# A change to a kernel

A Trainium2 kernel in raw Bass. Each change is traced through the code before it is run; then its result is given, and at the end why.

## The inputs

From the reference program:

~~~python
D_MODEL = 1024
BATCH = 1
SEQ = 1024
DEPTH = 1
EPS = 1e-6
D_CONV = D_MODEL // 2
CONV_K = 3
HEAD_DIM = 64
N_HEADS = (D_MODEL // 2) // HEAD_DIM
N_KV_HEADS = 2
GQA_GROUP = N_HEADS // N_KV_HEADS
D_ATTN = N_HEADS * HEAD_DIM
D_KV = N_KV_HEADS * HEAD_DIM
WINDOW = 128
BLK = 128
D_MIX = D_CONV + D_ATTN
D_IN_PROJ = 3 * D_CONV + D_ATTN + 2 * D_KV
N_EXPERTS = 64
TOP_K = 8
N_GROUPS = 8
TOPK_GROUPS = 4
D_EXPERT = D_MODEL // 4
ROUTED_SCALE = 2.5
MOE_BLK = 128
kernel_name = "hymba_conv_swa_sink_alibi_moe_block"
_drawn_inputs = setup_inputs
def setup_inputs(seed: int = 0) -> dict:
    key = jax.random.key(seed)
    ks = jax.random.split(key, 20)
    f32 = jnp.float32
    nrm = lambda k, shape, scale: jax.random.normal(k, shape, f32) * scale
    gain = lambda k, shape: 1.0 + 0.02 * jax.random.normal(k, shape, f32)
    L = DEPTH
    return {
        "x": jax.random.normal(ks[0], (BATCH, SEQ, D_MODEL), f32),
        "mix_norm_w": gain(ks[1], (L, D_MODEL)),
        "w_in": nrm(ks[2], (L, D_MODEL, D_IN_PROJ), D_MODEL ** -0.5),
        "conv_w": nrm(ks[3], (L, CONV_K, D_CONV), CONV_K ** -0.5),
        "q_norm_w": gain(ks[4], (L, HEAD_DIM)),
        "k_norm_w": gain(ks[5], (L, HEAD_DIM)),
        "sinks": nrm(ks[6], (L, N_HEADS), 0.5),
        "conv_out_norm_w": gain(ks[7], (L, D_CONV)),
        "attn_out_norm_w": gain(ks[8], (L, D_ATTN)),
        "w_out": nrm(ks[9], (L, D_MIX, D_MODEL), D_MIX ** -0.5),
        "ffn_norm_w": gain(ks[10], (L, D_MODEL)),
        "w_router": nrm(ks[11], (L, D_MODEL, N_EXPERTS), D_MODEL ** -0.5),
        "router_bias": nrm(ks[12], (L, N_EXPERTS), 0.01),
        "w_exp_gate": nrm(ks[13], (L, N_EXPERTS, D_MODEL, D_EXPERT), D_MODEL ** -0.5),
        "w_exp_up": nrm(ks[14], (L, N_EXPERTS, D_MODEL, D_EXPERT), D_MODEL ** -0.5),
        "w_exp_down": nrm(ks[15], (L, N_EXPERTS, D_EXPERT, D_MODEL), D_EXPERT ** -0.5),
        "w_sh_gate": nrm(ks[16], (L, D_MODEL, D_EXPERT), D_MODEL ** -0.5),
        "w_sh_up": nrm(ks[17], (L, D_MODEL, D_EXPERT), D_MODEL ** -0.5),
        "w_sh_down": nrm(ks[18], (L, D_EXPERT, D_MODEL), D_EXPERT ** -0.5),
    }
def setup_inputs(seed=0):
    import zlib
    import numpy as np
    out = dict(_drawn_inputs(seed))
    spreads = {}
    factors = {}
    for name, (base, spread) in spreads.items():
        noise = np.random.default_rng([zlib.crc32(name.encode()), seed]).standard_normal(out[name].shape)
        drawn = base * np.exp(spread * noise) if base else spread * noise
        out[name] = __import__('jax').numpy.asarray(drawn.astype(out[name].dtype))
    for name, factor in factors.items():
        out[name] = (out[name] * factor).astype(out[name].dtype)
    return out
~~~

## The kernel

This version passes the check below. Parts that the changes do not touch are left out, as marked.

~~~python
from contextlib import ExitStack
import concourse.bass as bass
from concourse import mybir
F32 = mybir.dt.float32
BF16 = mybir.dt.bfloat16
I32 = mybir.dt.int32
ALU = mybir.AluOpType
ACT = mybir.ActivationFunctionType
AX = mybir.AxisListType
P = 128
EPS = 1e-6
BIG = 1e30
# ... lines 13 to 15 left out
        self.t, self.par, self.buf, self.use = t, t % 2, (t + 1) % 3, t // 3 + 1
        self.rows = slice(t * P, (t + 1) * P)
def hymba_moe(nc, x, mix_norm_w, w_in, conv_w, q_norm_w, k_norm_w, sinks, conv_out_norm_w, attn_out_norm_w,
              w_out, ffn_norm_w, w_router, router_bias, w_exp_gate, w_exp_up, w_exp_down, w_sh_gate, w_sh_up,
              w_sh_down, out):
    S, D = x.shape[1], x.shape[2]
# ... lines 22 to 29 left out
    NE = w_router.shape[2]
    FE = w_exp_gate.shape[3]
    NG, TOPG, TOPK = 8, 4, 8
    EG = NE // NG
    NT = S // P
    KT = D // P
    FT = FE // P
    assert NT == 8 and KT == 8 and NKV == 2 and DC == DA == 512 and FT == 2
    HB = P // 2
    QUAD = 32
    JMAX = S * TOPK // P + NE // 2
    JT = JMAX + 6
    MIN_JOBS = S * TOPK // P
    ROW = S + HB
    NSLOT = 4
    NSH = NT - 3
    NLATE = NT - NSH
    MERGES = (NSH + 1) // 2
    LATE_SLOT = (NE + 1) % NSLOT
    LATE_LOADS = (NE - NSLOT) // NSLOT + 2
    SLOTW = 3 * KT * FE
    x2, out2 = x[0], out[0]
    mixw_d, convw_d = mix_norm_w[0], conv_w[0]
    with ExitStack() as ctx:
        def sb(name, shape, dt=F32):
            return ctx.enter_context(nc.sbuf_tensor(name, shape, dt))
        def sem(name):
            return ctx.enter_context(nc.semaphore(name))
# ... lines 58 to 62 left out
        psP = ctx.enter_context(nc.psum_tensor("psP", [P, 2, 512], F32))
        psT = ctx.enter_context(nc.psum_tensor("psT", [P, 8, 128], F32))
        psW = ctx.enter_context(nc.psum_tensor("psW", [P, 4, 512], F32))
        WIN = KT * DIN
        wts = sb("wts", [P, WIN + KT * D])
        w_in_sb = wts[:, 0:WIN].rearrange("p (k n) -> p k n", k=KT)
        w_out_sb = wts[:, WIN:WIN + KT * D].rearrange("p (k n) -> p k n", k=KT)
        assert WIN == 3 * SLOTW and KT * D >= SLOTW
        ident = sb("ident", [P, P])
# ... lines 72 to 88 left out
        one_col = sb("one_col", [P, 1])
# ... lines 90 to 120 left out
        dsq = qn = sb("dsq", [P, DA])
# ... lines 122 to 145 left out
        tabT = sb("tabT", [P, P + HB, 2])
        tabR = sb("tabR", [P, 2, P])
        jobrow = sb("jobrow", [JMAX, 6])
        jobrow_i = sb("jobrow_i", [JMAX, 2], I32)
        nb2 = sb("nb2", [NE, 2], BF16)
        at[0] = 0
        GUW = KT * FE
# ... lines 153 to 155 left out
        gu1, gu0 = (cut(2 * GUW).rearrange("p (m n) -> p m n", m=2) for _ in range(2))
        hT = [cut(FE).rearrange("p (f n) -> p f n", f=FT) for _ in range(2)]
        base = cut(2 * NE)
        tab_i = cut(JT)[0:HB, :].bitcast(I32)
        tab_w = cut(JT)
        tabB_i = cut(JT)[0:HB, :].bitcast(I32)
        gu_b = [gu0.rearrange("p m (k f) -> p m k f", k=KT), gu1.rearrange("p m (k f) -> p m k f", k=KT)]
        dn_b = wts[:, NSLOT * SLOTW:NSLOT * SLOTW + FT * D]
        sg, hh = dsq[:, 0:FE], dsq[:, FE:2 * FE]
# ... lines 165 to 173 left out
        ring_i = sb("ring_i", [P, JT + 1], I32)
        ringB_i = sb("ringB_i", [P, JT], I32)
        jend_f = bi.bitcast(I32)
        jend_i = sb("jend_i", [P, NE], I32)
        n_jobs = sb("n_jobs", [P, 15], I32)
# ... lines 179 to 183 left out
        sidx = [sb(f"sidx{b}", [HB, 2], I32) for b in range(2)]
# ... lines 185 to 246 left out
        s_gu = sem("gu")
        s_silu = sem("silu")
        s_h_ready = sem("h_ready")
        s_th = sem("th")
        s_hT_ready = sem("hT_ready")
        s_down = sem("down")
# ... lines 253 to 263 left out
        s_gu_copy = sem("gu_copy")
# ... lines 265 to 271 left out
        gu_ld = [sem(f"gu_ld{b}") for b in range(NSLOT)]
        dn_ld = [sem(f"dn_ld{b}") for b in range(NSLOT)]
# ... lines 274 to 288 left out
        def side(j):
            return (NSH - j) % 2
        def k_bank(T):
            return 1 - side(0) if T.t == NT - 1 else (NGR * T.t + NGR - 1) % 2
# ... lines 293 to 298 left out
        def pair_counts(eng, c):
            return (eng.value_load(n_jobs[0:1, 3 + c:4 + c], min_val=MIN_JOBS // 2 - c, max_val=JMAX // 2),
                    eng.value_load(n_jobs[0:1, 6 + c:7 + c], min_val=MIN_JOBS // 4 - c, max_val=JMAX // 4))
        def routed_jobs(eng, c, jobs, counts=None):
            pairs, full = counts or pair_counts(eng, c)
            with eng.Fori(0, full) as i:
                jobs(i * 2, (0, 1))
                jobs(i * 2 + 1, (0, 1))
            two = eng.alloc_register(f"two_{c}")
            eng.reg_load(two, n_jobs[0:1, 9 + c:10 + c])
            with eng.If_ne(two, 0):
                jobs(full * 2, (0, 1))
            one = eng.alloc_register(f"one_{c}")
            eng.reg_load(one, n_jobs[0:1, 12 + c:13 + c])
            with eng.If_ne(one, 0):
                jobs(pairs, (0,))
            return one
# ... lines 316 to 321 left out
        def _(sp):
# ... lines 323 to 367 left out
            def load_gu(slot, gate, up):
                w = wts[:, slot * SLOTW:slot * SLOTW + 2 * GUW]
                sp.dma_start(w[:, 0:GUW], gate.rearrange("(p k) f -> p (k f)", k=KT)).then_inc(gu_ld[slot], 16)
                sp.dma_start(w[:, GUW:2 * GUW], up.rearrange("(p k) f -> p (k f)", k=KT)).then_inc(gu_ld[slot], 16)
            def load_dn(slot, down):
                w = wts[:, slot * SLOTW + 2 * GUW:(slot + 1) * SLOTW]
                sp.dma_start(w, down.rearrange("(p k) f -> p (k f)", k=FT)).then_inc(dn_ld[slot], 16)
# ... lines 375 to 380 left out
            def shared_out(j):
                sp.wait_ge(s_y_ready, j + 1)
                sp.dma_start(out2[j * P:(j + 1) * P, :], ysb[:, side(j)]).then_inc(sh_st[side(j)], 16)
# ... lines 384 to 414 left out
            def expert(w, e):
                return w[0, bass.ds(e, 1)].rearrange("a k f -> (a k) f")
            sp.wait_ge(s_down, NSH)
# ... lines 418 to 420 left out
            with sp.Fori(0, (NE - NSLOT) // NSLOT) as i:
                for k in range(NSLOT):
                    e = i * NSLOT + NSLOT + k
                    slot = (k + 1) % NSLOT
                    ended_at = sp.value_load(jend_i[0:1, bass.ds(e - NSLOT, 1)], min_val=0, max_val=JMAX)
                    sp.wait_ge(s_gu, ended_at + NSH)
                    load_gu(slot, expert(w_exp_gate, e), expert(w_exp_up, e))
                    sp.wait_ge(s_down, ended_at + NSH)
                    load_dn(slot, expert(w_exp_down, e))
            ended_at = sp.value_load(jend_i[0:1, NE - NSLOT:NE - NSLOT + 1], min_val=0, max_val=JMAX)
            sp.wait_ge(s_gu, ended_at + NSH)
            load_gu(LATE_SLOT, w_sh_gate[0], w_sh_up[0])
            sp.wait_ge(s_down, ended_at + NSH)
            load_dn(LATE_SLOT, w_sh_down[0])
            n = sp.value_load(n_jobs[0:1, 0:1], min_val=MIN_JOBS, max_val=JMAX)
# ... lines 436 to 438 left out
            sp.wait_ge(s_gu_copy, n)
# ... lines 440 to 454 left out
        def _(pool):
# ... lines 456 to 460 left out
            nc.gpsimd.memset(ident[:, :], 0.0).then_inc(s_const_pool, 1)
            pool.wait_ge(s_const_pool, 2)
            nc.gpsimd.affine_select(out=ident[:, :], in_=ident[:, :], compare_op=ALU.not_equal, fill=1.0, base=0,
# ... lines 464 to 514 left out
            def scatter_slots(t):
# ... lines 516 to 518 left out
                for j in range(8):
# ... lines 520 to 522 left out
                    pool.indirect_dma_start(out=table[:, :],
                                            out_offset=bass.IndirectOffsetOnAxis(ap=slot_i[:, n:n + 1], axis=0),
# ... lines 525 to 552 left out
            for b in range(2):
                pool.indirect_dma_start(out=tabT[0:JMAX, b * HB:(b + 1) * HB, :].rearrange("p j c -> p (j c)"),
                                        out_offset=None, in_=table.rearrange("(r j) c -> r (j c)", j=HB),
                                        in_offset=bass.IndirectOffsetOnAxis(ap=jobrow_i[:, b:b + 1], axis=0),
                                        bounds_check=NE * ROW // HB - 1, oob_is_err=False).then_inc(s_jobs_ld, 16)
            xn_halves = xn_dram.rearrange("s (h n) -> (s h) n", h=2)
            def gather(j, par, copies):
                pool.wait_ge(s_xT_ready, j - (NSH + 1))
                nc.gpsimd.tensor_copy(gidx[:, 2 * par:2 * par + 2], rows_i[:, bass.ds((j - NSH) * 2, 2)]).then_inc(s_idx_cp, 1)
                pool.wait_ge(s_idx_cp, copies + 1)
                carry(pool)
                for g in range(2):
                    pool.indirect_dma_start(out=xg[:, par, g], out_offset=None, in_=xn_halves,
                                            in_offset=bass.IndirectOffsetOnAxis(ap=gidx[:, 2 * par + g:2 * par + g + 1], axis=0),
                                            bounds_check=2 * S - 1, oob_is_err=False).then_inc(g_ld[par], 16)
            def first_gather(r):
                if r >= 2:
                    pool.wait_ge(s_xT_ready, r - 1)
                for g in range(2):
                    pool.indirect_dma_start(out=xg[:, r % 2, g], out_offset=None, in_=xn_halves,
                                            in_offset=bass.IndirectOffsetOnAxis(ap=rows_i[:, 2 * r + g:2 * r + g + 1], axis=0),
                                            bounds_check=2 * S - 1, oob_is_err=False).then_inc(g_ld[r % 2], 16)
            def scatter(j, par, copies):
                nc.gpsimd.tensor_copy(sidx[0][:, par:par + 1], tab_i[0:HB, bass.ds(j - NSH, 1)]).then_inc(s_idx_cp, 1)
                nc.gpsimd.tensor_copy(sidx[1][:, par:par + 1], tabB_i[:, bass.ds(j - NSH, 1)]).then_inc(s_idx_cp, 1)
# ... lines 578 to 581 left out
                for b in range(2):
                    r = slice(b * HB, (b + 1) * HB)
                    pool.wait_ge(s_added[b], (j - NSH) * 16)
                    carry(pool)
                    pool.indirect_dma_start(out=(out2, x1_dram)[b][:, :],
                                            out_offset=bass.IndirectOffsetOnAxis(ap=sidx[b][:, par:par + 1], axis=0),
# ... lines 588 to 598 left out
            def jobs(i, ks):
                for k in ks:
# ... lines 601 to 603 left out
            one = routed_jobs(pool, 2, jobs)
            n_less_4 = pool.value_load(n_jobs[0:1, 2:3], min_val=MIN_JOBS - 4, max_val=JMAX - 4)
            def last_jobs(par):
                for m in range(4):
                    scatter(n_less_4 + (NSH + m), (par + m) % 2, n_less_4 * 3 + (2 * m))
            with pool.If_ne(one, 0):
                last_jobs(1)
            with pool.If_eq(one, 0):
                last_jobs(0)
            n = pool.value_load(n_jobs[0:1, 0:1], min_val=MIN_JOBS, max_val=JMAX)
# ... lines 614 to 622 left out
        def _(pe):
            def mm(out_, lhsT, rhs, start, stop):
                return nc.tensor.matmul(out_, lhsT, rhs, start=start, stop=stop)
            def t_x(T):
# ... lines 627 to 629 left out
                for k in range(KT):
                    i = nc.tensor.transpose(psT[:, k, :], x_sb[:, T.buf, k * P:(k + 1) * P], ident[:, :])
                i.then_inc(s_tx, 1)
            def project(T, g, ks=range(KT)):
                _, c0, n = GROUPS[g]
                bank = (NGR * T.t + g) % 2
                if 0 in ks:
# ... lines 637 to 640 left out
                for k in ks:
                    i = mm(psP[:, bank, 0:n], uT[:, k, :], w_in_sb[:, k, c0:c0 + n], k == 0, k == KT - 1)
                if KT - 1 in ks:
                    i.then_inc(s_proj, 1)
            def t_qk(T):
                pe.wait_ge(s_qk_norm, (T.t + 1) * 8)
                for hp in range(HP):
                    nc.tensor.transpose(psW[:, 0, hp * P:(hp + 1) * P], qn[:, hp * P:(hp + 1) * P], ident[:, :])
                nc.tensor.transpose(psP[:, k_bank(T), 2 * P:3 * P], kn[:, :], ident[:, :]).then_inc(s_tqk, 1)
            def scores(T):
# ... lines 651 to 655 left out
                for hp in range(HP):
                    for half in range(0 if T.t else 1, 2):
                        for kv in range(NKV):
# ... lines 659 to 661 left out
                            i = mm(o, qT[r, hp, :], kT[r, T.par if half else 1 - T.par, :], True, True)
                i.then_inc(s_scores, 1)
            def t_p(T, first, part=None):
                pe.wait_ge(s_exps, (T.t + 1) * 9 if part is None else T.t * 9 + (part + 1) * HP)
                for h in range(NH) if part is None else range(part * HP, (part + 1) * HP):
                    for half in range(1 if first else 0, 2):
                        n = h * 2 + half
                        i = nc.tensor.transpose(psW[:, n // 4, (n % 4) * P:(n % 4 + 1) * P],
                                                s_sb[:, h, half * P:(half + 1) * P], ident[:, :])
                i.then_inc(s_pt_half if part == 0 else s_pt, 1)
            def p_v(T, first, part=None):
# ... lines 673 to 676 left out
                for h in range(NH) if part is None else range(part * HP, (part + 1) * HP):
                    v = slice(DKV + (h // HP) * HD, DKV + (h // HP + 1) * HD)
                    o = psW[:, 0, h * HD:(h + 1) * HD]
                    if not first:
                        mm(o, pT[:, 2 * h, :], kv_sb[:, 1 - T.par, v], True, False)
                    i = mm(o, pT[:, 2 * h + 1, :], kv_sb[:, T.par, v], first, True)
                if part != 0:
                    i.then_inc(s_pv, 1)
            def t_y(T):
# ... lines 686 to 691 left out
                for k in range(KT):
                    i = nc.tensor.transpose(psT[:, k, :], ys[:, k * P:(k + 1) * P], ident[:, :])
                i.then_inc(s_ty, 1)
            def out_project(T, n):
                if n == 0:
                    pe.wait_ge(s_yT_ready, T.t + 1)
                for k in range(KT):
                    i = mm(psW[:, 2 + n, :], yT[:, k, :], w_out_sb[:, k, n * 512:(n + 1) * 512], k == 0, k == KT - 1)
                if n == 1:
                    i.then_inc(s_outproj, 1)
                elif T.t == NT - 1:
                    i.then_inc(s_out_half, 1)
            def t_xn(T):
                pe.wait_ge(s_xn_ready, (T.t + 1) * 3)
                for k in range(KT):
                    i = nc.tensor.transpose(psT[:, k, :], xn.rearrange("t (p k) -> t k p", k=KT)[:, k], ident[:, :])
                i.then_inc(s_txn, 1)
            def router(T):
                pe.wait_ge(s_xnT_ready, T.t + 1)
                for k in range(KT):
                    i = mm(psW[:, 1, 0:NE], xnT[:, k, :], wr[:, k, :], k == 0, k == KT - 1)
                i.then_inc(s_logits, 1)
            def position(T):
                pe.wait_ge(s_route, (T.t + 1) * N_RT)
                mm(psW[:, 1, 0:NE], ones_bf[:, :], msum[:, T.t, :], True, False)
                mm(psW[:, 1, 0:NE], tri_bf[:, :], m_all[:, T.t, :], False, False)
                mm(psW[:, 1, 0:NE], ones_bf[:, :], eo_bf[:, :], False, True).then_inc(s_position, 1)
            def step(T, N, NN, B):
# ... lines 720 to 731 left out
                elif N:
# ... lines 733 to 751 left out
                if first:
                    pe.wait_ge(s_wout_ld, 16)
                out_project(T, 0)
                if N:
                    t_qk(N)
                if B:
                    position(B)
# ... lines 759 to 770 stand in the diff
                    i = mm(psP[:, t % 2, :].rearrange("p (m f) -> p m f", m=2), buf[:, k, :], w[:, :, k, :], k == 0,
                           k == KT - 1)
                if KT - 1 in ks:
                    i.then_inc(s_gu, 1)
            def t_h_late(j, t):
                pe.wait_ge(s_h_ready, j + (t + 1))
                for f in range(FT):
                    i = nc.tensor.transpose(psP[:, t % 2, f * P:(f + 1) * P], hh[:, f * P:(f + 1) * P], ident[:, :])
                i.then_inc(s_th, 1)
            def down_late(j, t):
                pe.wait_ge(s_hT_ready, j + (t + 1))
# ... lines 782 to 785 left out
                for n in range(2):
                    for f in range(FT):
                        o = LATE_SLOT * SLOTW + 2 * GUW + f * D + n * 512
                        i = mm(psW[:, late_bank(t) + n, :], hT[(t + 1) % 2][:, f, :], wts[:, o:o + 512], f == 0, f == FT - 1)
                i.then_inc(s_down, 1)
            def gate_up(j, ks=range(KT)):
                buf, ld = shared_place(j)
                if 0 in ks:
                    pe.wait_ge(ld, 16)
                    if j >= 2:
                        pe.wait_ge(s_hT_ready, j - 1)
                w = wts[:, 0:2 * GUW].rearrange("p (m k f) -> p m k f", m=2, k=KT)
                for k in ks:
                    i = mm(psP[:, side(j), :].rearrange("p (m f) -> p m f", m=2), buf[:, k, :], w[:, :, k, :], k == 0,
                           k == KT - 1)
                if KT - 1 in ks:
# ... lines 802 to 808 stand in the diff
                    mm(psP[0:HB, par, :].rearrange("p (m f) -> p m f", m=2), xT[par][:, k, 0:HB], w[:, :, k, :], k == 0,
                       k == KT - 1)
# ... lines 811 to 820 stand in the diff
                    pe.wait_ge(s_hT_ready, j + 1)
                    pe.wait_ge(dn_ld[0], 16)
                    if j == NSH - 2:
                        pe.wait_ge(s_tab, 5)
                        pe.wait_ge(s_post_pe, 6)
                    elif j >= 1:
                        pe.wait_ge(s_y_ready, j)
                for n in ns:
                    for f in range(FT):
                        o = 2 * GUW + f * D + n * 512
# ... lines 831 to 846 stand in the diff
            for g in range(NGR):
                pe.wait_ge(win_ld[g], 16)
                project(tiles[0], g)
            t_x(tiles[1])
            pe.wait_ge(s_const_ld, 16 * N_CONST)
            front(step)
            pe.wait_ge(s_proj_out, NT * NGR)
            pe.wait_ge(gu_ld[0], 32)
            gate_up(0, range(0, 2))
            scores(TL)
            gate_up(0, range(2, KT))
            gate_up(1, range(0, 2))
            t_xn(TB)
            t_p(TL, False, 0)
            gate_up(1, range(2, 3))
            t_p(TL, False, 1)
            p_v(TL, False, 0)
# ... lines 864 to 870 stand in the diff
            position(TB)
            out_project(TL, 1)
            gate_up(1, range(6, KT))
            gate_up(2, range(0, 4))
            t_xn(TL)
# ... lines 876 to 882 stand in the diff
            gate_up(3, range(0, 1))
            pe.wait_ge(s_pos_ready, NT)
            mm(psW[0:NE, 1, 0:1], msum[:, NT, :], ones_bf[:, 0:1], True, True).then_inc(s_pre_pe, 1)
            gate_up(3, range(1, 4))
            pe.wait_ge(s_post, 4)
            mm(psW[:, 0, 0:2 * NE], nb_row[:, :], upper_bf[:, :], True, True)
            mm(psW[0:NE, 0, 2 * NE:2 * NE + 1], upper_bf[:, NE:2 * NE], nb2[:, 1:2], True, True) \
                .then_inc(s_post_pe, 1)
            gate_up(3, range(4, KT))
            pe.wait_ge(s_post, 6)
# ... lines 893 to 899 stand in the diff
            counts = pair_counts(pe, 1)
            gate_up(4, range(4, KT))
            pe.wait_ge(s_jobs_ld, 32)
            pe.wait_ge(s_tab_rep, 2)
            pe.wait_ge(s_post_pe, 6)
            pe.wait_ge(s_jobrow, 4)
            for g in range(2):
                nc.tensor.transpose(psT[:, g, :], tabR[:, g, :], ident[:, :])
# ... lines 908 to 916 stand in the diff
                    r = i * 2 + k
# ... lines 918 to 925 stand in the diff
                for m in range(2):
# ... lines 927 to 947 stand in the diff
        @block.scalar
        def _(act):
            A = nc.scalar.activation
            def x_square(T):
                act.wait_ge(x_ld[T.buf], T.use * 16)
                A(junk[:, :], x_sb[:, T.buf], ACT.Square, accum_out=st_x[:, 0:1]).then_inc(s_x_sq, 1)
            def read_group(T, g):
# ... lines 955 to 974 left out
                A(dst, psP[:, bank, 0:n], ACT.Copy, scale=st_x[:, 2:3]).then_inc(s_proj_out, 1)
            def read_qk(T):
# ... lines 977 to 979 left out
                A(qT.rearrange("p h n -> p (h n)"), psW[:, 0, :], ACT.Copy, scale=qw[:, 0:1]).then_inc(s_qkT, 1)
                A(kT[:, T.par, :], psP[:, k_bank(T), 2 * P:3 * P], ACT.Copy, scale=kw[:, 0:1]).then_inc(s_qkT, 1)
            def exps(T, first):
                a = P if first else 0
                act.wait_ge(s_soft, (T.t + 1) * 5)
                for h in range(NH):
                    A(s_sb[:, h, a:2 * P], s_sb[:, h, a:2 * P], ACT.Exp, bias=st_s[:, 2, h:h + 1],
                      accum_out=st_s[:, 4, h:h + 1]).then_inc(s_exps, 1)
                A(st_s[:, 5, :], st_s[:, 3, :], ACT.Exp).then_inc(s_exps, 1)
            def read_p(T, first):
                act.wait_ge(s_pt, T.t + 1)
                if first:
                    act.wait_ge(s_init_st, 32)
                    act.wait_ge(s_const_dve, CD + 3 + NH)
                    A(pT[:, :, :].rearrange("p (h a) k -> p h a k", a=2)[:, :, 1, :],
                      psW[:, :, :].rearrange("p b (a c k) -> p (b a) c k", a=2, c=2)[:, :, 1, :], ACT.Copy) \
                        .then_inc(s_pT_ready, 1)
                else:
                    act.wait_ge(s_pv, T.t)
                    A(pT.rearrange("p h k -> p (h k)"), psW[:, :, :].rearrange("p b n -> p (b n)"), ACT.Copy) \
                        .then_inc(s_pT_ready, 1)
            def y_conv_square(T):
                act.wait_ge(s_conv, (T.t + 1) * 6)
                A(junk[:, 0:DC], y_conv, ACT.Square, accum_out=st_y[:, 0, 0:1]).then_inc(s_yc_sq, 1)
            def y_conv_scale(T):
                act.wait_ge(s_yc_rms, (T.t + 1) * 2)
                A(y_conv, y_conv, ACT.Copy, scale=st_y[:, 2, 0:1]).then_inc(s_yc_scaled, 1)
            def y_attn_square(T):
                act.wait_ge(s_o_norm, (T.t + 1) * 3)
                A(junk[:, DC:2 * DC], y_attn, ACT.Square, accum_out=st_y[:, 0, 1:2]).then_inc(s_ya_sq, 1)
            def y_attn_scale(T):
                act.wait_ge(s_ya_rms, (T.t + 1) * 2)
                A(y_attn, y_attn, ACT.Copy, scale=st_y[:, 2, 1:2]).then_inc(s_ya_scaled, 1)
            def x1_square(T):
                act.wait_ge(s_x1_ready, T.t + 1)
                A(junk[:, :], x_sb[:, T.buf], ACT.Square, accum_out=st_n[:, 0:1]).then_inc(s_x1_sq, 1)
            def read_xn(T):
                act.wait_ge(s_txn, T.t + 1)
                act.wait_ge(s_outproj, T.t + 1)
                A(xnT, psT[:, :, :], ACT.Copy).then_inc(s_xnT_ready, 1)
            def sigmoid(T):
                act.wait_ge(s_logits, T.t + 1)
                act.wait_ge(s_yT_ready, T.t + 1)
                A(sc[:, :], psW[:, 1, 0:NE], ACT.Sigmoid).then_inc(s_sigm, 1)
# ... lines 1024 to 1057 left out
            x_square(tiles[1])
            act.wait_ge(s_const_ld, 16 * N_CONST)
            read_qk(tiles[0])
            front(step)
            def silu(j, par):
                act.wait_ge(s_gu, j + 1)
                if not (isinstance(j, int) and j == 0):
                    act.wait_ge(s_h_ready, j)
# ... lines 1066 to 1078 stand in the diff
                    for b in range(2):
                        act.wait_ge(sh_st[b], 16 * ((NSH + b) // 2))
                else:
# ... lines 1082 to 1094 stand in the diff
            act.wait_ge(s_pt, NT)
            act.wait_ge(s_pv, NT - 1)
            A(pT[:, NH:2 * NH, :].rearrange("p h k -> p (h k)"), psW[:, 2:4, :].rearrange("p b n -> p (b n)"),
              ACT.Copy).then_inc(s_pT_ready, 1)
            act.wait_ge(s_tqk, NT)
            silu(0, side(0))
            y_attn_square(TL)
            y_attn_scale(TL)
            read_h(0)
# ... lines 1104 to 1106 left out
            silu(1, side(1))
            read_xn(TL)
            sigmoid(TL)
            read_h(1)
            silu(2, side(2))
            for j in range(3, NSH):
                silu(j, side(j))
                read_h(j - 1)
                if j == 3:
                    act.wait_ge(dn_ld[0], 16)
                    A(dn_b, wts[:, 2 * GUW:2 * GUW + FT * D], ACT.Copy).then_inc(s_dn_copy, 1)
            read_h(NSH - 1)
# ... lines 1119 to 1146 stand in the diff
            V = nc.vector
            def mean_eps(tmp, src, n, sem_):
                V.tensor_scalar(tmp, src, 1.0 / n, EPS, ALU.mult, ALU.add).then_inc(sem_, 1)
            def constants():
                dve.wait_ge(s_const_pool, 15)
                V.memset(one_col[:, :], 1.0).then_inc(s_const_dve, 1)
                V.memset(eq[:, :, :], 0.0).then_inc(s_const_dve, 1)
                for q in range(P // QUAD):
                    i = V.memset(half_col[q * QUAD:(q + 1) * QUAD, :], float(q % 2))
# ... lines 1156 to 1406 left out
            y_conv_rms(tiles[0])
            def turn_x(j, par, nth):
                dve.wait_ge(g_ld[par], nth * 32)
                dve.wait_ge(s_gu, j - 1)
                for b in range(2):
                    rows = xg[b * HB:(b + 1) * HB, par].rearrange("t g (u i k) -> t u g k i", u=2, k=KT)
                    for u in range(2):
# ... lines 1414 to 1427 stand in the diff
                for g in range(2):
                    toks = tabT[:, 0:P, 0].rearrange("j (b g t) -> j b g t", b=2, g=2)[:, :, g, :].unsqueeze(2)
                    V.tensor_copy(tabR[:, g, :].rearrange("j (b h t) -> j b h t", b=2, h=2), bc(toks, [P, 2, 2, QUAD])) \
                     .then_inc(s_tab_rep, 1)
            def read_tab():
                dve.wait_ge(s_tab_t, 1)
                for g in range(2):
                    V.scalar_tensor_tensor(out=rows_i.rearrange("p (j g) -> p g j", g=2)[:, g], in0=psT[:, g, 0:JT],
                                           scalar=2.0, in1=bc(half_col[:, 0:1], [P, JT]), op0=ALU.mult, op1=ALU.add) \
                     .then_inc(s_tab, 1)
                V.tensor_copy(tab_i, psW[0:HB, 1, 0:JT]).then_inc(s_tab, 1)
                V.tensor_copy(tab_w, psW[:, 1, P:P + JT]).then_inc(s_tab, 1)
                V.tensor_copy(tabB_i, psW[0:HB, 1, 2 * P:2 * P + JT]).then_inc(s_tab, 1)
            def read_shared(j, par):
                dve.wait_ge(s_down, j + 1)
# ... lines 1443 to 1446 left out
            def loaded_gu(e):
                for sl in range(NSLOT):
                    loads = (e + (NSLOT - sl)) // NSLOT
                    dve.wait_ge(gu_ld[sl], (loads + (1 >> loads)) * 32)
            def copy_gu(r, par):
                e = dve.value_load(ringB_i[0:1, bass.ds(r, 1)], min_val=1, max_val=NE)
                loaded_gu(e)
                V.tensor_copy(gu_b[par].rearrange("p m k f -> p m (k f)"),
                              wts[:, bass.ds((e % NSLOT) * SLOTW, 2 * GUW)].rearrange("p (m n) -> p m n", m=2)) \
                 .then_inc(s_gu_copy, 1)
# ... lines 1457 to 1465 left out
            o_norm(TL)
            h_mul(0, side(0), one_col[:, 0:1])
            y_attn_rms(TL)
            read_yT(TL)
            route(TB)
            read_pos(TB)
            slots(TB)
# ... lines 1473 to 1479 stand in the diff
            dve.wait_ge(s_pre_pe, 1)
            V.tensor_scalar(cnt_i[:, 0:1], psW[0:NE, 1, 0:1], 1.0, float(HB - 1), ALU.max, ALU.add).then_inc(s_post, 1)
            dve.wait_ge(s_post, 1)
            V.tensor_scalar(cnt_i[:, 1:2], cnt_i[:, 0:1], 6, None, ALU.arith_shift_right).then_inc(s_post, 1)
            dve.wait_ge(s_post, 2)
# ... lines 1485 to 1491 stand in the diff
            dve.wait_ge(x1_st[1], 8 * NT)
            dve.wait_ge(s_post_pe, 1)
            V.tensor_copy(jend_col[:, :], psW[0:NE, 0, 2 * NE:2 * NE + 1]).then_inc(s_post, 1)
            dve.wait_ge(s_post, 5)
            V.tensor_scalar(ended[:, :], iota_j[:, :], jend_col[:, 0:1], None, ALU.is_ge).then_inc(s_post, 1)
            V.tensor_copy(base, psW[:, 0, 0:2 * NE]).then_inc(s_post, 1)
            V.memset(ring_i[:, 0:1], 0).then_inc(s_post, 1)
# ... lines 1499 to 1503 left out
            V.tensor_copy(jobrow[:, 0:4], psW[0:JMAX, 1, 256:260]).then_inc(s_jobrow_pe, 1)
            dve.wait_ge(s_jobrow_pe, 1)
            for b in range(2):
                V.scalar_tensor_tensor(out=jobrow[:, 4 + b:5 + b], in0=jobrow[:, 2 * b:2 * b + 1],
                                       scalar=float(ROW // HB), in1=iota_p[0:JMAX, b:b + 1], op0=ALU.mult,
# ... lines 1509 to 1513 left out
            V.tensor_scalar(ring_i[:, 1:JT + 1], psW[:, 1, 0:JT], 1.0, float(NE), ALU.add, ALU.min) \
             .then_inc(s_post_pe, 1)
            V.tensor_scalar(ringB_i[:, :], psW[:, 1, JT:2 * JT], 1.0, float(NE), ALU.add, ALU.min) \
             .then_inc(s_post_pe, 1)
            dve.wait_ge(s_post_pe, 4)
            V.tensor_scalar(n_jobs[:, 0:1], jend_i[:, NE - 1:NE], 0.0, None, ALU.add).then_inc(s_post_pe, 1)
            dve.wait_ge(s_post_pe, 6)
            V.tensor_scalar(n_jobs[:, 1:2], n_jobs[:, 0:1], -2.0, None, ALU.add).then_inc(s_post, 1)
            V.tensor_scalar(n_jobs[:, 2:3], n_jobs[:, 0:1], -4.0, None, ALU.add).then_inc(s_post, 1)
            dve.wait_ge(s_post, 11)
            V.tensor_scalar(n_jobs[:, 3:6], n_jobs[:, 0:3], 1, None, ALU.arith_shift_right).then_inc(s_n_jobs, 1)
            V.tensor_scalar(n_jobs[:, 6:9], n_jobs[:, 0:3], 2, None, ALU.arith_shift_right).then_inc(s_n_jobs, 1)
            dve.wait_ge(s_n_jobs, 2)
            V.scalar_tensor_tensor(out=n_jobs[:, 9:12], in0=n_jobs[:, 6:9], scalar=-2.0, in1=n_jobs[:, 3:6],
                                   op0=ALU.mult, op1=ALU.add).then_inc(s_n_jobs, 1)
# ... lines 1529 to 1542 stand in the diff
            turn_x(NSH + 1, 1, 1)
            dve.wait_ge(s_xn_st, 32 * NT)
# ... lines 1545 to 1566 stand in the diff
                last_jobs(0)
            def late_out(t):
                dve.wait_ge(ab_ld[t], 32)
                V.tensor_tensor(ab[:, t, 0], ab[:, t, 0], ab[:, t, 1], ALU.add).then_inc(s_ab, 1)
                dve.wait_ge(s_ab, t + 1)
                dve.wait_ge(s_down, less_2 + (NSH + 3 + t))
# ... lines 1573 to 1579 stand in the diff
            dve.wait_ge(ab_ld[t], 32)
            for c in range(2):
                cols = slice(c * 512, (c + 1) * 512)
                V.tensor_tensor(ab[:, t, 0, cols], ab[:, t, 0, cols], ab[:, t, 1, cols], ALU.add).then_inc(s_ab, 1)
                dve.wait_ge(s_ab, NLATE + c)
                dve.wait_ge(s_down, less_2 + (NSH + 3 + t))
                V.tensor_tensor(ab[:, t, 1, cols], psW[:, late_bank(t) + c, :], ab[:, t, 0, cols], ALU.add) \
# ... lines 1587 to 1607 left out
~~~

## The check

Each version is built for the chip and then run in the instruction-level simulator with its race detector on. The run must end, and the outputs must be finite and agree with the reference within bounds. A version can fail by a data race, a semaphore race, a deadlock, NaN or inf, wrong values, a read of memory that it has not written, or a refusal by the build. The simulator fills memory that was never written with NaN and refuses most reads of bytes that still belong to an earlier tile. The race detector takes semaphore waits and drains, with what follows from them, as order. Queue order serves between TensorE's matmuls and transposes, except in the row-tile case below; on another engine it does not order a compute instruction's write after an earlier compute instruction's read, whatever the distance. It also counts as data races, when nothing orders them, two engines on one PSUM bank and 32-partition quadrant, reads included; two matmuls from different row tiles of one tiling mode into one bank and quadrant; and two Pool instructions in which different Q7 cores both read or both write the same 16 partitions, the cores being counted from each operand's start partition. A wait on an engine's compute instruction covers its earlier compute instructions. Most reads of SBUF or PSUM bytes last written under another tensor's name are refused, padding included.

## Change 1, to the kernel above

~~~diff
--- before.py
+++ after.py
@@ -759,12 +759,14 @@
                 if NN:
                     t_x(NN)
                 out_project(T, 1)
-            def gate_up_late(t, ks):
+            def gate_up_late(n, t, ks):
                 buf, ld = shared_place(NSH + t)
                 if 0 in ks:
                     pe.wait_ge(ld, 16)
                     pe.wait_ge(gu_ld[LATE_SLOT], 32 * LATE_LOADS)
-                    if t >= 2:
+                    if t == 0:
+                        pe.wait_ge(s_h_ready, n + NSH)
+                    elif t >= 2:
                         pe.wait_ge(s_hT_ready, n + (NSH + t - 1))
                 w = wts[:, LATE_SLOT * SLOTW:LATE_SLOT * SLOTW + 2 * GUW].rearrange("p (m k f) -> p m k f", m=2, k=KT)
                 for k in ks:
@@ -802,7 +804,7 @@
                     i.then_inc(s_gu, 1)
             def gate_up_halves(j, par, w0):
                 pe.wait_ge(s_xT_ready, j - (NSH - 1))
-                pe.wait_ge(s_hT_ready, j - 1)
+                pe.wait_ge(s_h_ready, j - 1)
                 pe.wait_ge(s_gu_copy, j - (NSH - 1))
                 w = wts[:, bass.ds(w0, 2 * GUW)].rearrange("p (m k f) -> p m k f", m=2, k=KT)
                 for k in range(KT):
@@ -811,10 +813,10 @@
                     i = mm(psP[HB:P, par, :].rearrange("p (m f) -> p m f", m=2), xT[par][:, k, HB:P], gu_b[par][:, :, k, :],
                            k == 0, k == KT - 1)
                 i.then_inc(s_gu, 1)
-            def t_h(j, to):
+            def t_h(j):
                 pe.wait_ge(s_h_ready, j + 1)
                 for f in range(FT):
-                    i = nc.tensor.transpose(to[:, f * P:(f + 1) * P], hh[:, f * P:(f + 1) * P], ident[:, :])
+                    i = nc.tensor.transpose(psP[:, side(j), f * P:(f + 1) * P], hh[:, f * P:(f + 1) * P], ident[:, :])
                 i.then_inc(s_th, 1)
             def down(j, ns=(0, 1)):
                 if 0 in ns:
@@ -831,16 +833,16 @@
                         i = mm(psW[:, shared_bank(j) + n, :], hT[1 - side(j)][:, f, :], wts[:, o:o + 512], f == 0, f == FT - 1)
                 if 1 in ns:
                     i.then_inc(s_down, 1)
-            def down_halves(j, w0):
+            def down_halves(j, par, w0):
                 pe.wait_ge(s_hT_ready, j + 1)
                 pe.wait_ge(s_y_ready, j)
                 pe.wait_ge(s_dn_copy, j - (NSH - 2))
                 for n in range(2):
                     for f in range(FT):
                         o = f * D + n * 512
-                        mm(psW[0:HB, 2 + n, :], hT[0][:, f, 0:HB], wts[:, bass.ds(w0 + (2 * GUW + o), 512)], f == 0,
+                        mm(psW[0:HB, 2 + n, :], hT[1 - par][:, f, 0:HB], wts[:, bass.ds(w0 + (2 * GUW + o), 512)], f == 0,
                            f == FT - 1)
-                        i = mm(psW[HB:P, 2 + n, :], hT[0][:, f, HB:P], dn_b[:, o:o + 512], f == 0, f == FT - 1)
+                        i = mm(psW[HB:P, 2 + n, :], hT[1 - par][:, f, HB:P], dn_b[:, o:o + 512], f == 0, f == FT - 1)
                 i.then_inc(s_down, 1)
             pe.wait_ge(s_const_pool, 3)
             t_x(tiles[0])
@@ -864,7 +866,7 @@
             p_v(TL, False, 1)
             router(TB)
             gate_up(1, range(3, 4))
-            t_h(0, psP[:, side(0), :])
+            t_h(0)
             t_y(TL)
             gate_up(1, range(4, 6))
             out_project(TL, 0)
@@ -876,7 +878,7 @@
             gate_up(2, range(4, 5))
             router(TL)
             gate_up(2, range(5, KT))
-            t_h(1, psP[:, side(1), :])
+            t_h(1)
             pe.wait_ge(s_x1_ready, NT)
             down(0)
             position(TL)
@@ -893,7 +895,7 @@
             mm(psW[:, 1, 0:2 * JT], ones_bf[0:NE, :], ended[:, :], True, True)
             mm(psW[0:JMAX, 1, 256:258], ended[:, 0:JMAX], nb2[:, :], True, True)
             mm(psW[0:JMAX, 1, 258:260], ended[:, JT:JT + JMAX], nb2[:, :], True, True).then_inc(s_post_pe, 1)
-            t_h(2, psP[:, side(2), :])
+            t_h(2)
             down(1)
             gate_up(4, range(0, 4))
             pe.wait_ge(s_n_jobs, 4)
@@ -908,9 +910,9 @@
             for n, (j0, c) in enumerate(((0, 0), (0, 1), (HB, 0))):
                 i = nc.tensor.transpose(psW[:, 1, n * P:(n + 1) * P], tabT[:, j0:j0 + P, c], ident[:, :])
             i.then_inc(s_tab_t, 1)
-            t_h(3, psP[:, side(3), :])
+            t_h(3)
             down(2)
-            t_h(4, psP[:, side(4), :])
+            t_h(4)
             down(3)
             def jobs(i, ks):
                 for k in ks:
@@ -918,8 +920,7 @@
                     was = pe.value_load(ring_i[0:1, bass.ds(r, 1)], min_val=0, max_val=NE)
                     now = pe.value_load(ring_i[0:1, bass.ds(r + 1, 1)], min_val=1, max_val=NE)
                     gate_up_halves(r + NSH, k, (now % NSLOT) * SLOTW)
-                    down_halves(r + NSH - 1, (was % NSLOT) * SLOTW)
-                    t_h(r + NSH, psW[:, 0, :])
+                    down_halves(r + NSH - 1, 1 - k, (was % NSLOT) * SLOTW)
             one = routed_jobs(pe, 1, jobs, counts)
             def last_jobs(par):
                 n_less_2 = pe.value_load(n_jobs[0:1, 1:2], min_val=MIN_JOBS - 2, max_val=JMAX - 2)
@@ -927,21 +928,23 @@
                     was = pe.value_load(ring_i[0:1, bass.ds(n_less_2 + m, 1)], min_val=0, max_val=NE)
                     now = pe.value_load(ring_i[0:1, bass.ds(n_less_2 + (m + 1), 1)], min_val=1, max_val=NE)
                     gate_up_halves(n_less_2 + (NSH + m), (par + m) % 2, (now % NSLOT) * SLOTW)
-                    down_halves(n_less_2 + (NSH - 1 + m), (was % NSLOT) * SLOTW)
-                    t_h(n_less_2 + (NSH + m), psW[:, 0, :])
+                    down_halves(n_less_2 + (NSH - 1 + m), (par + m + 1) % 2, (was % NSLOT) * SLOTW)
+            def end_of_jobs(par):
+                last_jobs(par)
+                n = pe.value_load(n_jobs[0:1, 0:1], min_val=MIN_JOBS, max_val=JMAX)
+                last = pe.value_load(ring_i[0:1, bass.ds(n, 1)], min_val=0, max_val=NE)
+                gate_up_late(n, 0, range(0, 3))
+                down_halves(n + (NSH - 1), (par + 1) % 2, (last % NSLOT) * SLOTW)
             with pe.If_ne(one, 0):
-                last_jobs(1)
+                end_of_jobs(1)
             with pe.If_eq(one, 0):
-                last_jobs(0)
+                end_of_jobs(0)
             n = pe.value_load(n_jobs[0:1, 0:1], min_val=MIN_JOBS, max_val=JMAX)
-            last = pe.value_load(ring_i[0:1, bass.ds(n, 1)], min_val=0, max_val=NE)
-            gate_up_late(0, range(0, 3))
-            down_halves(n + (NSH - 1), (last % NSLOT) * SLOTW)
-            gate_up_late(0, range(3, KT))
+            gate_up_late(n, 0, range(3, KT))
             for t in range(1, NLATE):
-                gate_up_late(t, range(0, 2))
+                gate_up_late(n, t, range(0, 2))
                 t_h_late(n + NSH, t - 1)
-                gate_up_late(t, range(2, KT))
+                gate_up_late(n, t, range(2, KT))
                 down_late(n + NSH, t - 1)
             t_h_late(n + NSH, NLATE - 1)
             down_late(n + NSH, NLATE - 1)
@@ -1066,13 +1069,9 @@
                 A(sg, psP[:, par, 0:FE], ACT.Silu).then_inc(s_silu, 1)
             def read_h(j):
                 act.wait_ge(s_th, j + 1)
-                if isinstance(j, int) and j < NSH:
-                    if j >= 2:
-                        act.wait_ge(s_down, j - 1)
-                    A(hT[1 - side(j)].rearrange("p f n -> p (f n)"), psP[:, side(j), 0:FE], ACT.Copy).then_inc(s_hT_ready, 1)
-                else:
-                    act.wait_ge(s_down, j)
-                    A(hT[0].rearrange("p f n -> p (f n)"), psW[:, 0, 0:FE], ACT.Copy).then_inc(s_hT_ready, 1)
+                if j >= 2:
+                    act.wait_ge(s_down, j - 1)
+                A(hT[1 - side(j)].rearrange("p f n -> p (f n)"), psP[:, side(j), 0:FE], ACT.Copy).then_inc(s_hT_ready, 1)
             def read_y(j, par, static):
                 act.wait_ge(s_down, j + 1)
                 if static:
@@ -1082,13 +1081,21 @@
                     act.wait_ge(s_added[0], (j - (NSH + 1)) * 16)
                     act.wait_ge(s_added[1], (j - (NSH + 1)) * 16)
                 A(ysb[:, par], psW[:, 2:4, :].rearrange("p a n -> p (a n)"), ACT.Copy).then_inc(s_y_ready, 1)
-            def copy_dn(r):
-                e = act.value_load(ringB_i[0:1, bass.ds(r, 1)], min_val=1, max_val=NE)
+            def expert_b(r):
+                return act.value_load(ringB_i[0:1, bass.ds(r, 1)], min_val=1, max_val=NE)
+            def copy_dn(r, e):
                 act.wait_ge(s_down, r + NSH)
                 for sl in range(NSLOT):
                     loads = (e + (NSLOT - sl)) // NSLOT
                     act.wait_ge(dn_ld[sl], (loads + (1 >> loads)) * 16)
                 A(dn_b, wts[:, bass.ds((e % NSLOT) * SLOTW + 2 * GUW, FT * D)], ACT.Copy).then_inc(s_dn_copy, 1)
+            def copy_gu(r, par, e):
+                for sl in range(NSLOT):
+                    loads = (e + (NSLOT - sl)) // NSLOT
+                    act.wait_ge(gu_ld[sl], (loads + (1 >> loads)) * 32)
+                act.wait_ge(s_gu, r + (NSH - 1))
+                A(gu_b[par].rearrange("p m k f -> p (m k f)"), wts[:, bass.ds((e % NSLOT) * SLOTW, 2 * GUW)], ACT.Copy) \
+                    .then_inc(s_gu_copy, 1)
             x1_square(TB)
             exps(TL, False)
             read_xn(TB)
@@ -1119,28 +1126,39 @@
             act.wait_ge(s_n_jobs, 4)
             n_less_2 = act.value_load(n_jobs[0:1, 1:2], min_val=MIN_JOBS - 2, max_val=JMAX - 2)
             silu(NSH, 0)
-            read_h(NSH)
-            copy_dn(0)
+            copy_dn(0, expert_b(0))
+            act.wait_ge(s_gu_copy, 2)
+            copy_gu(2, 0, expert_b(2))
             silu(NSH + 1, 1)
+            e = expert_b(1)
             read_y(NSH, 0, True)
-            read_h(NSH + 1)
-            copy_dn(1)
+            copy_dn(1, e)
+            copy_gu(3, 1, expert_b(3))
             def jobs(i, ks):
                 for k in ks:
-                    j = i * 2 + (NSH + 2 + k)
-                    silu(j, k)
-                    read_y(j - 1, 1 - k, False)
-                    read_h(j)
-                    copy_dn(i * 2 + (2 + k))
-            one = routed_jobs(act, 1, jobs)
+                    r = i * 2 + (2 + k)
+                    silu(r + NSH, k)
+                    e = expert_b(r)
+                    read_y(r + (NSH - 1), 1 - k, False)
+                    copy_dn(r, e)
+                    copy_gu(r + 2, k, expert_b(r + 2))
+            one = routed_jobs(act, 2, jobs)
+            def last_jobs(par):
+                n_less_4 = act.value_load(n_jobs[0:1, 2:3], min_val=MIN_JOBS - 4, max_val=JMAX - 4)
+                for m in range(2):
+                    silu(n_less_4 + (NSH + 2 + m), (par + m) % 2)
+                    e = expert_b(n_less_4 + (2 + m))
+                    read_y(n_less_4 + (NSH + 1 + m), (par + m + 1) % 2, False)
+                    copy_dn(n_less_4 + (2 + m), e)
+                read_y(n_less_4 + (NSH + 3), (par + 1) % 2, False)
             with act.If_ne(one, 0):
-                read_y(n_less_2 + (NSH + 1), 0, False)
+                last_jobs(1)
             with act.If_eq(one, 0):
-                read_y(n_less_2 + (NSH + 1), 1, False)
+                last_jobs(0)
             for t in range(NLATE):
                 silu(n_less_2 + (NSH + 2 + t), t % 2)
-                act.wait_ge(s_th, n_less_2 + (NSH + 3 + t))
-                act.wait_ge(s_down, n_less_2 + (NSH + 1 + t))
+                act.wait_ge(s_th, NSH + 1 + t)
+                act.wait_ge(s_down, n_less_2 + (NSH + 2 + max(t - 1, 0)))
                 A(hT[(t + 1) % 2].rearrange("p f n -> p (f n)"), psP[:, t % 2, 0:FE], ACT.Copy).then_inc(s_hT_ready, 1)
         @block.vector
         def _(dve):
@@ -1414,14 +1432,24 @@
                         i = V.transpose(xT[par][u * HB:(u + 1) * HB, :, b * HB:(b + 1) * HB]
                                         .rearrange("p k (g t) -> p g k t", g=2), rows[:, u])
                 i.then_inc(s_xT_ready, 1)
-            def h_mul(j, par, w):
+            def h_mul(j, par, w, shared=0):
                 dve.wait_ge(s_silu, j + 1)
-                if not (isinstance(j, int) and j == 0):
-                    dve.wait_ge(s_th, j)
+                if shared:
+                    dve.wait_ge(s_th, shared)
+                elif not (isinstance(j, int) and j == 0):
+                    dve.wait_ge(s_hT_ready, j)
                 V.scalar_tensor_tensor(out=hh.rearrange("t (f p) -> t p f", f=FT),
                                        in0=sg.rearrange("t (p f) -> t p f", f=FT), scalar=w,
                                        in1=psP[:, par, FE:2 * FE].rearrange("t (p f) -> t p f", f=FT),
                                        op0=ALU.mult, op1=ALU.mult).then_inc(s_h_ready, 1)
+            def turn_h(j, par):
+                dve.wait_ge(s_h_ready, j + 1)
+                dve.wait_ge(s_down, j - 1)
+                for q in range(P // QUAD):
+                    for t in range(P // QUAD):
+                        i = V.transpose(hT[1 - par][q * QUAD:(q + 1) * QUAD, :, t * QUAD:(t + 1) * QUAD],
+                                        hh[t * QUAD:(t + 1) * QUAD].rearrange("t (f q p) -> t q f p", f=FT, p=QUAD)[:, q])
+                i.then_inc(s_hT_ready, 1)
             front(step)
             def repeat_tab():
                 dve.wait_ge(s_jobs_ld, 32)
@@ -1473,7 +1501,7 @@
             x1_add_last(TL)
             xn_rms(TL)
             xn_scale(TL)
-            h_mul(1, side(1), one_col[:, 0:1])
+            h_mul(1, side(1), one_col[:, 0:1], 1)
             route(TL)
             read_pos(TL)
             slots(TL)
@@ -1485,7 +1513,7 @@
             V.tensor_copy(nb2[:, 1:2], cnt_i[:, 1:2]).then_inc(s_post, 1)
             dve.wait_ge(s_post, 3)
             V.tensor_copy(nb_row[:, :], bc(nb2[:, 1:2], [NE, P])).then_inc(s_post, 1)
-            h_mul(2, side(2), one_col[:, 0:1])
+            h_mul(2, side(2), one_col[:, 0:1], 2)
             read_shared(0, side(0))
             dve.wait_ge(s_txn, NT)
             dve.wait_ge(x1_st[0], 8 * NT)
@@ -1529,14 +1557,14 @@
             V.scalar_tensor_tensor(out=n_jobs[:, 12:15], in0=n_jobs[:, 3:6], scalar=-2.0, in1=n_jobs[:, 0:3],
                                    op0=ALU.mult, op1=ALU.add).then_inc(s_n_jobs, 1)
             dve.wait_ge(s_post_pe, 5)
-            h_mul(3, side(3), one_col[:, 0:1])
+            h_mul(3, side(3), one_col[:, 0:1], 3)
             dve.wait_ge(s_gu, 3)
             dve.wait_ge(s_xnT_st, 16 * NT)
             copy_gu(0, 0)
             read_shared(1, side(1))
             repeat_tab()
             read_tab()
-            h_mul(4, side(4), one_col[:, 0:1])
+            h_mul(4, side(4), one_col[:, 0:1], 4)
             read_shared(2, side(2))
             turn_x(NSH, 0, 1)
             read_shared(3, side(3))
@@ -1545,22 +1573,23 @@
             copy_gu(1, 1)
             h_mul(NSH, 0, tab_w[:, 0:1])
             read_shared(NSH - 1, side(NSH - 1))
+            turn_h(NSH, 0)
             turn_x(NSH + 2, 0, 2)
-            copy_gu(2, 0)
             h_mul(NSH + 1, 1, tab_w[:, 1:2])
+            turn_h(NSH + 1, 1)
             turn_x(NSH + 3, 1, 2)
-            copy_gu(3, 1)
             def jobs(i, ks):
                 for k in ks:
                     r = i * 2 + (2 + k)
                     h_mul(r + NSH, k, tab_w[:, bass.ds(r, 1)])
+                    turn_h(r + NSH, k)
                     turn_x(r + (NSH + 2), k, i + 3)
-                    copy_gu(r + 2, k)
             one = routed_jobs(dve, 2, jobs)
             less_2 = dve.value_load(n_jobs[0:1, 1:2], min_val=MIN_JOBS - 2, max_val=JMAX - 2)
             def last_jobs(par):
                 for m in range(2):
                     h_mul(less_2 + (NSH + m), (par + m) % 2, tab_w[:, bass.ds(less_2 + m, 1)])
+                    turn_h(less_2 + (NSH + m), (par + m) % 2)
             with dve.If_ne(one, 0):
                 last_jobs(1)
             with dve.If_eq(one, 0):
@@ -1573,7 +1602,7 @@
                 V.tensor_tensor(ab[:, t, 1], psW[:, late_bank(t):late_bank(t) + 2, :].rearrange("p a n -> p (a n)"), ab[:, t, 0], ALU.add) \
                  .then_inc(s_late, 1)
             for t in range(NLATE):
-                h_mul(less_2 + (NSH + 2 + t), t % 2, one_col[:, 0:1])
+                h_mul(less_2 + (NSH + 2 + t), t % 2, one_col[:, 0:1], NSH + t if t else 0)
                 if t:
                     late_out(t - 1)
             t = NLATE - 1
~~~

### Trace

1. The hunks in order.
 - `gate_up_late` gains `n` and, at t=0, a wait on `s_h_ready`; bank psP[0].
 - `gate_up_halves` waits `s_h_ready >= j-1` instead of `s_hT_ready`; bank psP[par].
 - `t_h` now serves shared jobs only and writes psP[side(j)].
 - `down_halves` reads `hT[1 - par]` instead of `hT[0]`.
 - The PE jobs lose `t_h`. The job tail moves into `end_of_jobs(par)`.
 - ACT: `read_h` is shared-only. A new `copy_gu` and `expert_b` appear, `routed_jobs(act, 2)` is followed by two last jobs, and the late waits on `s_th` and `s_down` change.
 - DVE: `h_mul` waits `s_hT_ready` or, for shared and later late jobs, `s_th`. New `turn_h` writes hT, and `copy_gu` for r>=2 leaves DVE.

2. Does `turn_h` compute the same transpose? The output is hT[q*32+p, f, t*32+tt]. The input view `"t (f q p) -> t q f p"` with FT=2, p=32 gives q=4, and `[:,q]` has shape [32,2,32], so the element is hh[t*32+tt, f*128+q*32+p]. The old PE form put hh[:, f*128+p] in row p of block f. They agree. The Trainium skill (VectorE) says the DVE transposes 32×32 blocks only; each instruction covers two such blocks, and sixteen instructions cover 128 by 256. Starts are 0, 32, 64, 96; hh and hT are SBUF. `dsq` is F32 by default, and `cut` is bitcast to I32, so hT is 4 bytes wide. The operands are legal on the printed evidence.

3. Are hT parities right? Shared job 4 has side 1, so `read_h(4)` writes hT[0]. The first routed PE trip k=0 calls `down_halves(4, 1, ...)`, reading hT[0]. Job 5 has par 0: `turn_h(5,0)` writes hT[1], and `down_halves(5, 0, ...)` at k=1 reads hT[1]. For n odd, par=1: r=n-2 is odd, r=n-1 has parity 0, and the final `down_halves(n+4, (1+1)%2)` reads hT[1], which `turn_h(n+4, 0)` wrote. The even case mirrors it.

4. Is an hT buffer overwritten early? `turn_h(j)` waits `s_down >= j-1`, so down of job j-2 is complete. For j=5 that is 4: `down(3)`, the reader of hT[1], has ended. For j=6 it is 5: job 4, the reader of hT[0]. The old ACT writes are behind those downs through `s_hT_ready`. Closed.

5. hh and sg. `turn_h(j)` waits `s_h_ready >= j+1` for its own engine's write, as a same-engine read-after-write needs. `h_mul(j+1)` waits `s_hT_ready >= j+1`, raised by the sixteenth transpose; a wait covers earlier instructions, so overwriting hh is ordered. `h_mul(5)` waits 5, the ACT increment of `read_h(4)`, which follows PE's `t_h(4)`. Shared calls pass 1,2,3,4, equal to the old `s_th >= j`. sg is protected by `silu`'s `s_h_ready >= j`.

6. Does the weaker PE wait leave psP exposed? Bank par was last read by `silu(j-2)` and `h_mul(j-2)`; the latter waits for the former and raises `s_h_ready` to j-1. For j=5, bank 0 was also read by ACT's `read_h(3)`, which `s_h_ready >= 4` does not cover. PE's own `down(3)`, issued earlier, waits `s_hT_ready >= 4`, so that read is done. For j=6, bank 1 and `read_h(4)`: `down_halves(4)` waits `s_hT_ready >= 5` before it. Closed by those waits, not by the changed line.

7. Two engines now raise `s_hT_ready`: ACT to 5, DVE from 6 to n+5, ACT again. DVE's first follows its wait for 5. ACT's late one waits `s_down >= n+5`, and that down waited for n+5. `s_gu_copy`: DVE raises 1 and 2, and ACT executes `act.wait_ge(s_gu_copy, 2)` before `copy_gu(2)`. The increments are fully ordered, so no wait can be met by a wrong one.

8. ACT's `copy_gu(r+2, k)` overwrites gu_b[k], read by job r. It waits `s_gu >= r+2+4 = r+6`, which job j=r+5 raises. Source loads are awaited with the same counts as DVE's `loaded_gu`. SP reloads the slot after `s_gu` of a job that waited for this copy. The Copy is SBUF to SBUF, 2*8*256 = 4096 elements, with a dynamic source as `copy_dn` has. Legal.

9. Could that copy block ACT for ever? Worst case, one half block per expert: job r+2 uses expert indices up to 2r+5. SP issues that gate/up load after the down load of 2r+4, which may need `s_down >= r+6`, job r's down. That down needs `s_dn_copy >= r+2` and `s_y_ready >= r+5`; ACT's `copy_dn(r)` and `read_y(r+4)` precede `copy_gu(r+2)`. It also needs `turn_h(r+5)`, fed by the `silu` at the start of the same trip, and PE's gate_up of r+1, whose copy came in trip r-1. First trip: `copy_gu(2)` may need job 0's down; `copy_dn(0)` is already issued and `read_shared(4)` on DVE raises `s_y_ready` to 5. No cycle.

10. DVE in trip r: `turn_h(r+5)` needs `s_down >= r+4`, older than gate_up of r, and `turn_x(r+7)` needs `s_gu >= r+6`, already reached by the silu it followed. No cycle either.

11. ACT's trip counts: the loop covers n-4 jobs, r=2..n-3, copying gu up to n-1. With 0 and 1 from DVE, that totals n, as SP's `s_gu_copy, n` wants. `last_jobs` does silu n+3 and n+4, down copies n-2 and n-1, read_y n+2, n+3, then n+4. With the initial dn copy, `s_dn_copy` reaches n+1, the value `down_halves(n+4)` requires. n_jobs[2] and c=2 columns are written before `s_n_jobs` reaches 4, which ACT awaited. The largest `ringB_i` index is n-1.

12. The tail. `gate_up_late(n,0)` waits `s_h_ready >= n+5`: every routed psP read is over, so bank 1 at t=1 is free too. At t=2, `s_hT_ready >= n+6` covers ACT's read of bank 0. `s_th` is 5 after shared jobs and 6 after `t_h_late(0)`: ACT's NSH+1+t fits, and DVE's `h_mul` at t=1 waits NSH+1 = 6. ACT's hT writes: t=0 and t=1 wait `s_down >= n+5`, t=2 waits n+6, the down_late(0) that read hT[1]. `read_y(n+4)` needs the down that PE issues after three late matmuls, which need only `s_h_ready >= n+5` and loads; no cycle.

13. Lines 782-785, holding late waits, and 1587-1607 are left out; psW bank 0 merely loses a user (the old routed `t_h`), so no printed hazard arises there.

14. Weighing: no fault was found. The riskiest new accesses are `gate_up_halves(5)` on psP[0], closed by `down(3)`'s `s_hT_ready` wait, and `turn_h`'s write of hT, closed by `dve.wait_ge(s_down, j - 1)`. The forecast is a pass, with remaining doubt in the hidden lines.

Verdict before the run: it passes the check (chance of passing: 85 in 100).

### Result

The version passed the check. It also gave the right result on a Trainium2 chip.

## Why change 1 passed

A near version failed with a data race:

~~~text
RaceCondition: Single-core race (core 0)
WRITE(dsq) without proper synchronization with prior op READ(dsq) which is DVE instruction #575, but this WRITE is only synchronized with DVE instructions through #573.
Prior Instruction I-8420 : DVE StreamTranspose wait:S[down]>=4 out=[dt.float32@area_set+13568:[[14336, 32], [128, 2], [1, 32]]] in=[dt.float32@dsq_set+256:[[512, 32], [128, 2], [1, 32]]] 
[cut]
~~~

From that version to this one:

~~~diff
--- before.py
+++ after.py
@@ -1145,10 +1145,11 @@
             one = routed_jobs(act, 2, jobs)
             def last_jobs(par):
+                n_less_4 = act.value_load(n_jobs[0:1, 2:3], min_val=MIN_JOBS - 4, max_val=JMAX - 4)
                 for m in range(2):
-                    silu(n_less_2 + (NSH + m), (par + m) % 2)
-                    e = expert_b(n_less_2 + m)
-                    read_y(n_less_2 + (NSH - 1 + m), (par + m + 1) % 2, False)
-                    copy_dn(n_less_2 + m, e)
-                read_y(n_less_2 + (NSH + 1), (par + 1) % 2, False)
+                    silu(n_less_4 + (NSH + 2 + m), (par + m) % 2)
+                    e = expert_b(n_less_4 + (2 + m))
+                    read_y(n_less_4 + (NSH + 1 + m), (par + m + 1) % 2, False)
+                    copy_dn(n_less_4 + (2 + m), e)
+                read_y(n_less_4 + (NSH + 3), (par + 1) % 2, False)
             with act.If_ne(one, 0):
                 last_jobs(1)
@@ -1436,4 +1437,6 @@
                 if shared:
                     dve.wait_ge(s_th, shared)
+                elif not (isinstance(j, int) and j == 0):
+                    dve.wait_ge(s_hT_ready, j)
                 V.scalar_tensor_tensor(out=hh.rearrange("t (f p) -> t p f", f=FT),
                                        in0=sg.rearrange("t (p f) -> t p f", f=FT), scalar=w,
@@ -1569,5 +1572,5 @@
             dve.wait_ge(s_xn_st, 32 * NT)
             copy_gu(1, 1)
-            h_mul(NSH, 0, tab_w[:, 0:1], NSH)
+            h_mul(NSH, 0, tab_w[:, 0:1])
             read_shared(NSH - 1, side(NSH - 1))
             turn_h(NSH, 0)
@@ -1600,5 +1603,5 @@
                  .then_inc(s_late, 1)
             for t in range(NLATE):
-                h_mul(less_2 + (NSH + 2 + t), t % 2, one_col[:, 0:1], NSH + t)
+                h_mul(less_2 + (NSH + 2 + t), t % 2, one_col[:, 0:1], NSH + t if t else 0)
                 if t:
                     late_out(t - 1)
~~~

The easiest place to break is `hh`, a slice of `dsq`. For routed jobs PE transposes used to read it; now `turn_h` reads it on the Vector engine, the engine that writes it in `h_mul`. The check's rule says queue order outside TensorE does not order a write after an earlier read. What closes it is `dve.wait_ge(s_hT_ready, j)` in `h_mul`: `turn_h(j-1)` raises that semaphore to j on its sixteenth transpose, and a wait on it covers the earlier fifteen.

The near version lacked that branch, so a routed `h_mul` after the first waited on nothing that follows the transposes. Its message names a write of `dsq` against StreamTranspose I-8420, DVE #575, with the write ordered only through #573. The printed `S[down]>=4` is `j - 1` for j = 5, and `dsq_set+256` is where `hh` begins, so the reader is the first transpose of `turn_h(NSH, 0)`. The writer is likely `h_mul(NSH + 1, 1, ...)`; the message does not name it.

The late call's own wait was as weak: `NSH + t` at t = 0 asked `s_th` for 5, already reached after the shared jobs. `NSH + t if t else 0` sends it to `s_hT_ready` at n + 5, the last `turn_h`. No race was open there, though: the late `silu` before it waits `s_gu` at n + 6, which PE raises only after `down_halves(n + (NSH - 1), ...)` has waited for `s_hT_ready` at n + 5.

The trace in hindsight. The forecast was right. Step 5 decided it: `h_mul(j+1)` waits for j+1, which the sixteenth transpose of `turn_h(j)` raises. The near version's race shows that this line is needed. The closing step instead ranked psP[0] and hT as riskiest; both closures recount correctly. Step 9 rested on left-out lines for `read_shared` raising `s_y_ready`, and step 13 left its late waits open; the simulator pass settles these for the check, and the chip run gave the right result. Step 2's dtype, given on printed evidence, is confirmed by `dt.float32` on both operands in the message.

To carry over. When a transpose moves from TensorE to the Vector engine that also writes its source buffer, check that the next write waits on the semaphore raised by the last transpose, and check the first call after the loop as well.
